# A change to a kernel

A Trainium2 kernel in Tile for eight cores. Each change is traced through the code before it is run; then its result is given, and at the end why.

## The inputs

From the reference program:

~~~python
D_MODEL = 1024
BATCH = 1
SEQ = 512
DEPTH = 1
HEAD_DIM = 64
DSA_GROUPS = ((128, 1), (512, 4), (2048, 16))
DSA_HEADS_PER_GROUP = 4
DSA_HEADS = DSA_HEADS_PER_GROUP * len(DSA_GROUPS)
MOBA_HEADS = 8
MOBA_BLOCK = 256
MOBA_TOPK = 3
MOBA_Q_CHUNK = 64
D_FF = ((8 * D_MODEL // 3 + 127) // 128) * 128
DSA_WIDTH = DSA_HEADS * HEAD_DIM
MOBA_WIDTH = MOBA_HEADS * HEAD_DIM
DSA_OUT = DSA_HEADS_PER_GROUP * HEAD_DIM
IN_WIDTH = 3 * DSA_WIDTH + 3 * MOBA_WIDTH + 2 * D_MODEL
EPS = 1e-6
NEG = -1e30
kernel_name = "hybrid_dilated_moba_macaron"
f32 = jnp.float32
_drawn_inputs = setup_float32
def setup_float32(seed: int = 0) -> dict:
    key = jax.random.key(0)
    ks = jax.random.split(key, 16)
    def dense(k, fan_in, fan_out):
        return jax.random.normal(k, (DEPTH, fan_in, fan_out), f32) * fan_in ** -0.5
    def gain(k):
        return 1.0 + 0.02 * jax.random.normal(k, (DEPTH, D_MODEL), f32)
    return {
        "x": jax.random.normal(ks[0], (BATCH, SEQ, D_MODEL), f32),
        "norm_ffn1": gain(ks[1]),
        "ffn1_gate": dense(ks[2], D_MODEL, D_FF),
        "ffn1_up": dense(ks[3], D_MODEL, D_FF),
        "ffn1_down": dense(ks[4], D_FF, D_MODEL),
        "norm_mix": gain(ks[5]),
        "w_in": dense(ks[6], D_MODEL, IN_WIDTH),
        "w_up_a": dense(ks[7], DSA_OUT, D_MODEL),
        "w_up_b": dense(ks[8], MOBA_WIDTH, D_MODEL),
        "w_out": dense(ks[9], D_MODEL, D_MODEL),
        "norm_ffn2": gain(ks[10]),
        "ffn2_gate": dense(ks[11], D_MODEL, D_FF),
        "ffn2_up": dense(ks[12], D_MODEL, D_FF),
        "ffn2_down": dense(ks[13], D_FF, D_MODEL),
        "norm_final": 1.0 + 0.02 * jax.random.normal(ks[14], (D_MODEL,), f32),
    }
def setup_float32(seed=0):
    import zlib
    import numpy as np
    out = dict(_drawn_inputs(seed))
    spreads = {}
    factors = {'norm_ffn1': 5.979, 'norm_mix': 7.312, 'norm_ffn2': 7.537, 'norm_final': 2.878}
    for name, (base, spread) in spreads.items():
        noise = np.random.default_rng([zlib.crc32(name.encode()), seed]).standard_normal(out[name].shape)
        drawn = base * np.exp(spread * noise) if base else spread * noise
        out[name] = __import__('jax').numpy.asarray(drawn.astype(out[name].dtype))
    for name, factor in factors.items():
        out[name] = (out[name] * factor).astype(out[name].dtype)
    return out
def setup_inputs():
    return {k: jnp.asarray(v).astype(jnp.bfloat16) for k, v in setup_float32(0).items()}
~~~

## The kernel

This version passes the check below.

~~~python
import contextlib
import numpy as np
from concourse import mybir
import concourse.bass as bass
W8 = ("core_a", "core_b", "hbm")
bf = mybir.dt.bfloat16
f16 = mybir.dt.float16
f32 = mybir.dt.float32
AF = mybir.ActivationFunctionType
OP = mybir.AluOpType
AX = mybir.AxisListType
P = 128
FN = (118, 117, 117)
EPS = 1e-6
GROUPS = [list(range(8))]
def input_shard_spec():
    c = (None, None, W8)
    return {
        "ffn1_gate": c, "ffn1_up": c, "ffn1_down": c,
        "ffn2_gate": c, "ffn2_up": c, "ffn2_down": c,
        "w_up_a": c, "w_up_b": c, "w_out": c,
        "norm_mix": (None, W8), "norm_ffn2": (None, W8),
    }
def _tables():
    import ml_dtypes
    NEG = -1e30
    row = np.arange(128)
    r, a = row // 32, row % 32
    mask = np.zeros((4, 128, 512), np.float32)
    for T in range(4):
        qpos = 128 * T + 4 * a + r
        kpos = 128 * (T - 1) + np.arange(256)
        d = qpos[:, None] - kpos[None, :]
        mask[T, :, :256] = np.where((d >= 0) & (d <= 128) & (kpos >= 0)[None, :], 0, NEG)
        H = T // 2
        w = 64 * (H + 1)
        d4 = (32 * T + a)[:, None] - np.arange(w)[None, :]
        mask[T, :, 256:256 + w] = np.where(d4 >= 0, 0, NEG)
        mask[T, :, 256 + w:256 + 2 * w] = np.where((d4 >= 0) & (d4 % 4 == 0), 0, NEG)
    mask = mask.reshape(2, 2, 128, 512).transpose(1, 2, 0, 3).reshape(2, 128, 1024)
    tri = np.where(row[:, None] >= row[None, :], 0, NEG).astype(np.float32)
    cb = np.concatenate([np.eye(128, dtype=np.float32), tri], 1).astype(ml_dtypes.bfloat16)
    pos = np.arange(512)
    rq = pos.reshape(4, 32, 4).transpose(0, 2, 1).reshape(4, 128)
    rk = pos.reshape(128, 4).T.reshape(512)
    qa = np.zeros((8, 4, 3, 256), np.float32)
    ka = np.zeros((8, 4, 3, 640), np.float32)
    am = np.zeros((8, 1, 1024), np.float32)
    for c in range(8):
        j, h = c // 2, c % 2
        am[c, 0, :512] = 2.0 ** -(c + 1)
        am[c, 0, 512:] = pos
        for g in range(3):
            s = np.float32(2.0) ** np.float32(-8.0 * (4 * g + j + 1) / 12)
            hi = np.float32(np.float16(s))
            lo = np.float32(s - hi)
            q = rq[h::2].reshape(256)
            qa[c, 0, g], qa[c, 1, g] = hi, lo
            qa[c, 2, g] = qa[c, 3, g] = -q
            kp = pos if g == 0 else rk
            o = 128 if g == 0 else 0
            ka[c, 0, g, o:o + 512] = ka[c, 1, g, o:o + 512] = kp
            ka[c, 2, g, o:o + 512], ka[c, 3, g, o:o + 512] = hi, lo
    h16 = np.float16
    return (mask.astype(ml_dtypes.bfloat16), cb, qa.reshape(8, 4, 768).astype(h16),
            ka.reshape(8, 4, 1920).astype(h16), am.astype(h16))
def kernel(tc, ins, outs):
    nc = tc.nc
    mask_d, cb_d, qa_d, ka_d, am_d = [nc.inline_tensor(t, name=f"ct{i}") for i, t in enumerate(_tables())]
    out = outs[0][0]
    x_d = ins["x"][0]
    V, S, G, T_, SP = nc.vector, nc.scalar, nc.gpsimd, nc.tensor, nc.sync
    ET = mybir.EngineType
    pid = SP.partition_id()
    pj = pid // 2
    pkv = pj * 64 + (pid % 2) * 768 + 768
    pe_pid = T_.partition_id()
    pe_h = pe_pid % 2
    pe_k = (pe_pid // 2) * 2
    dv_pid = V.partition_id()
    dv_h = dv_pid % 2
    dv_k = (dv_pid // 2) * 2
    dep = mybir.DependencyInfo(mybir.DependencyClass.Sync, mybir.DependencyReason.DATA)
    with contextlib.ExitStack() as st:
        sb = st.enter_context(tc.sbuf_pool(name="sb", bufs=1))
        pp = st.enter_context(tc.psum_pool(name="pp", bufs=8))
        def ps():
            return pp.tile([P, 512], f32, name="ps", tag="ps")
        def t(shape, dt, name):
            return sb.tile(shape, dt, name=name)
        def tmp(name, w=256, dt=f32, bufs=3):
            return sb.tile([P, w], dt, name=name, tag=name, bufs=bufs)
        A = [[t([P, 8, 256], f16, f"A{i}{h}") for i in range(3)] for h in range(2)]
        X1 = t([P, 2, 8, 256], f16, "X1")
        X2 = t([P, 2, 8, 256], f16, "X2")
        h1 = X2
        MGF = t([P, 2, 8, 260], f16, "MGF")
        SS1 = [t([P, 8, 2], f32, f"SS1{h}") for h in range(2)]
        SS2 = [t([P, 8, 2], f32, f"SS2{h}") for h in range(2)]
        YM = [t([64, 8, 256], f16, f"YM{h}") for h in range(2)]
        YA = [t([64, 8, 128], f16, f"YA{h}") for h in range(2)]
        KX = [t([64, 8, 3, 256], f16, f"KX{h}") for h in range(2)]
        shared = KX + A[0] + A[1] + [X1, X2, MGF] + YA + SS1 + SS2 + YM
        cc = st.enter_context(tc.collective(replica_groups=GROUPS, shared_outs=[b[:] for b in shared], sems=32))
        sems = list(cc.sems)
        sent = {}
        def bcast(key, dst, src, repeat="R p f -> S p R f", **kw):
            sem = sems.pop(0)
            if "rearrange" not in kw:
                kw["repeat"] = repeat
            n = cc.remote_dma_broadcast_einops(dst, src, remote_sem=sem, **kw)
            sent[key] = cc.last_trigger
            cc.wait_inc(sem, n, acquire=[dst])
        def load(out_, in_, key=None, after=None):
            d = SP.dma_start(out=out_, in_=in_)
            if after is not None:
                tc.add_manual_dep(d.ins, after.ins.name, dep, reason="paced")
            if key is not None:
                tc.add_manual_dep(d.ins, sent[key].ins.name, dep, reason="paced")
        st.enter_context(tc.manual_schedule(engines={ET.PE, ET.Activation, ET.DVE, ET.SP, ET.Pool}))
        zw = t([P, 512], f16, "zw")
        V.memset(zw[:], 0.0)
        epst = t([P, 1], f32, "epst")
        V.memset(epst[:], EPS)
        ones = t([P, P], f16, "ones")
        G.memset(ones[:], 1.0)
        onesb = t([P, 1], bf, "onesb")
        G.memset(onesb[:], 1.0)
        nhalf = t([P, 2], f32, "nhalf")
        G.memset(nhalf[:], -0.5)
        eps8 = t([P, 8], f32, "eps8")
        G.memset(eps8[:], EPS / 8)
        kD = t([68, 3, 640], f16, "kD")
        vN = t([P, 5, 128], f16, "vN")
        G.memset(kD[0:64, 0, 0:128], 0.0)
        G.memset(vN[:, 0, :], 0.0)
        dum = t([P, 1], f32, "dum")
        S.activation(dum[:], epst[:], AF.Silu)
        def warm(n):
            wps = ps()
            for _ in range(n):
                T_.matmul(wps[:], zw[:, 0:128], zw[:], start=True, stop=True)
        xs = t([P, 4, 1024], bf, "xs")
        xv = x_d.rearrange("(t p) f -> p t f", p=P)
        cb = t([P, 256], bf, "cb")
        grow = t([8, 128], bf, "grow")
        grow2 = t([2, 128], bf, "grow2")
        def wload(name, src, cols=352, tag=None):
            return sb.tile([P, 8, cols], bf, name=name, tag=tag or name), src.rearrange("(a p) f -> p a f", p=P)
        def dload(name, src, key=None, after=None):
            w = sb.tile([P, 8, 3, 128], bf, name=name, tag="wd")
            s_ = src.rearrange("(R f) c -> R f c", R=8)
            load(w[0:117], s_[:, 0:351, :].rearrange("R (p i) c -> p R i c", i=3), key, after)
            load(w[117:118, :, 0:1, :], s_[:, 351:352, :].rearrange("R (p i) c -> p R i c", i=1), key, after)
            return w
        load(xs[:, 0, :], xv[:, 0, :])
        load(cb[:], cb_d[:, :])
        load(xs[:, 1, :], xv[:, 1, :])
        load(grow[:], ins["norm_ffn1"][0].rearrange("(k p) -> k p", p=P))
        wg1, sg1 = wload("wg1", ins["ffn1_gate"][0], tag="wg")
        load(wg1[:], sg1)
        wu1, su1 = wload("wu1", ins["ffn1_up"][0], tag="wu")
        load(wu1[:], su1)
        for i in (2, 3):
            load(xs[:, i, :], xv[:, i, :])
        wd1 = dload("wd1", ins["ffn1_down"][0])
        S.dma_start(out=grow2[0:1, :], in_=ins["norm_mix"][:, :])
        S.dma_start(out=grow2[1:2, :], in_=ins["norm_ffn2"][:, :])
        idb, tri = cb[:, 0:128], cb[:, 128:256]
        id16 = t([P, P], f16, "id16")
        V.tensor_copy(zw[:, 511:512], zw[:, bass.ds(dv_h, 1)])
        id2 = t([P, P], bf, "id2")
        def rsq(out_ap, mse_ap, n):
            G.tensor_tensor(out_ap, mse_ap, nhalf[:, 0:n], OP.pow)
        gall = t([P, 10], f32, "gall")
        ssx = t([P, 8], f32, "ssx")
        rx = t([P, 4], f32, "rx")
        def stat(i, halves=True):
            h = 512
            scr = tmp("scra", 512, bf, 2)
            S.activation(scr[:], xs[:, i, 0:h], AF.Square, scale=1.0 / 32, accum_out=ssx[:, 2 * i:2 * i + 1])
            scr = tmp("scrv", 512, bf, 2)
            V.scalar_tensor_tensor(scr[:], xs[:, i, h:], 1.0 / 1024, xs[:, i, h:], OP.mult, OP.mult, accum_out=ssx[:, 2 * i + 1:2 * i + 2])
            def rest():
                sx = tmp("sx", 1)
                V.scalar_tensor_tensor(sx[:], ssx[:, 2 * i:2 * i + 1], EPS, ssx[:, 2 * i + 1:2 * i + 2], OP.add, OP.add)
                rsq(rx[:, i:i + 1], sx[:], 1)
            return rest
        dgx = {}
        def xdiag(i):
            dgx[i] = tmp("dg", 128, f16)
            V.tensor_scalar_mul(dgx[i][:], id16[:], rx[:, i:i + 1])
        def xpose(i):
            za, zb, zc = ps(), ps(), ps()
            for k in range(8):
                z, c = (za, k) if k < 3 else (zc, 0) if k == 3 else (zb, k - 4)
                T_.matmul(z[:, c * 128:(c + 1) * 128], xs[:, i, k * 128:(k + 1) * 128], dgx[i][:], start=True, stop=True)
            H, o = i // 2, (i % 2) * 128
            for k in range(3):
                S.activation(h1[:, H, k, o:o + 128], za[:, k * 128:(k + 1) * 128], AF.Copy, scale=gall[:, k:k + 1])
            def rest():
                V.tensor_scalar_mul(h1[:, H, 3, o:o + 128], zc[:, 0:128], gall[:, 3:4])
                V.tensor_tensor(h1[:, H, 4:8, o:o + 128], zb[:].rearrange("p (k f) -> p k f", k=4),
                                gall[:, 4:8].unsqueeze(2).to_broadcast([P, 4, 128]), OP.mult)
            return rest
        warm(9)
        stat(0)()
        V.tensor_copy(id16[:], idb)
        zg = ps()
        T_.matmul(zg[:, 0:8], grow[:], idb[0:8, 0:8], start=True, stop=True)
        r1 = stat(1)
        xdiag(0)
        r1()
        V.tensor_copy(gall[:, 0:8], zg[:, 0:8])
        e0 = xpose(0)
        xdiag(1)
        e0()
        xpose(1)()
        V.tensor_scalar_mul(id2[:], idb, 2.0)
        hg = t([P, 1], f32, "hg")
        hg2 = t([P, 1], f32, "hg2")
        def gu_mm(i, H, rhs, w, z, o, c=0, m=256, mid=None):
            n = FN[i]
            for k in range(8):
                T_.matmul(z[0:n, o:o + m], w[:, k, i:352:3], rhs[:, H, k, c:c + m], start=(k == 0), stop=(k == 7))
                if mid and k == 3:
                    mid()
        def gu_out(i, H, z, rb, key):
            n = FN[i]
            a = tmp("a", 256, f16, 4)
            sg = tmp("sg")
            if rb is None:
                S.activation(sg[0:n], z[0:n, 0:256], AF.Silu)
                V.tensor_tensor(a[0:n], sg[0:n], z[0:n, 256:512], OP.mult)
            else:
                gn, un = tmp("gn"), tmp("un")
                r = rb[0:n, H * 256:H * 256 + 256]
                V.tensor_tensor(gn[0:n], z[0:n, 0:256], r, OP.mult)
                S.activation(sg[0:n], gn[0:n], AF.Silu)
                V.tensor_tensor(un[0:n], z[0:n, 256:512], r, OP.mult)
                V.tensor_tensor(a[0:n], sg[0:n], un[0:n], OP.mult)
            bcast((key, H, i), A[H][i][0:n], a[0:n])
        win = ins["w_in"][0].rearrange("(a p) f -> p a f", p=P)
        wA, wB, wC, wD, wE, wGa, wGb = [t([P, 8, 128], bf, n) for n in ("wA", "wB", "wC", "wD", "wE", "wGa", "wGb")]
        def hl(w, o, col, key):
            load(w[:, :, o:o + 64], win[:, :, bass.ds(col, 64)], key)
        M0 = 2304
        hl(wB, 0, pkv, None)
        hl(wB, 64, pkv + 256, None)
        hl(wC, 0, pkv + 512, None)
        hl(wC, 64, pj * 64 + 512, None)
        zz = [ps() for _ in range(3)]
        for q in range(2):
            for i in range(3):
                gu_mm(i, 0, h1, wg1, zz[i], 128 * q, 128 * q, 128)
        for i in (2, 3):
            stat(i)()
        for i in (2, 3):
            xdiag(i)
        gu_mm(0, 0, h1, wu1, zz[0], 256)
        gu_out(0, 0, zz[0], None, "f1")
        gu_mm(1, 0, h1, wu1, zz[1], 256)
        xpose(2)()
        gu_out(1, 0, zz[1], None, "f1")
        gu_mm(2, 0, h1, wu1, zz[2], 256)
        xpose(3)()
        gu_out(2, 0, zz[2], None, "f1")
        zg2 = ps()
        T_.matmul(zg2[:, 0:2], grow2[:], idb[0:2, 0:2], start=True, stop=True)
        V.tensor_copy(gall[:, 8:10], zg2[:, 0:2])
        V.tensor_scalar_mul(hg[:], gall[:, 8:9], 0.5)
        V.tensor_scalar_mul(hg2[:], gall[:, 9:10], 0.5)
        hl(wA, 0, pid * 64 + M0, ("f1", 0, 2))
        hl(wA, 64, pid * 64 + M0 + 512, ("f1", 0, 2))
        hl(wE, 0, pid * 64 + M0 + 1024, ("f1", 0, 2))
        x1 = t([P, 512], f32, "x1")
        x1g2 = t([P, 512], f32, "x1g2")
        sq1 = t([P, 512], bf, "sq1")
        for i in range(3):
            z = ps()
            gu_mm(i, 1, h1, wg1, z, 0)
            gu_mm(i, 1, h1, wu1, z, 256)
            gu_out(i, 1, z, None, "f1")
        def down1(H):
            z = ps()
            for i in range(3):
                n = FN[i]
                for R in range(8):
                    T_.matmul(z[:, 0:256], wd1[0:n, R, i, :], A[H][i][0:n, R, :], start=(i == 0 and R == 0), stop=(i == 2 and R == 7))
                if i == 0:
                    if H == 1:
                        ss1(0)
                    for k in range(2):
                        T_.matmul(z[:, k * 128:(k + 1) * 128], xs[:, 2 * H + k, bass.ds(pe_pid * 128, 128)], id2[:], start=False, stop=False)
            x1g = tmp("x1g", 256, f16, 2)
            S.activation(x1g[:], z[:, 0:256], AF.Copy, scale=hg[:])
            bcast(("x1", H), X1[:, H], x1g[:])
            cs = slice(H * 256, H * 256 + 256)
            S.activation(sq1[:, cs], z[:, 0:256], AF.Square, scale=1.0 / 64)
            def rest():
                V.tensor_scalar_mul(x1[:, cs], z[:, 0:256], 0.5)
                return V.tensor_scalar_mul(x1g2[:, cs], x1[:, cs], gall[:, 9:10])
            return rest
        def ss1(H):
            zs = ps()
            for k in range(2):
                c0 = (2 * H + k) * 128
                T_.matmul(zs[:, k:k + 1], sq1[:, c0:c0 + 128], onesb[:], start=True, stop=True)
            cs1 = tmp("cs1", 2)
            V.tensor_scalar_add(cs1[:], zs[:, 0:2], EPS / 8)
            bcast(("ss1", H), SS1[H][:], cs1[:])
        S.activation(dum[:], epst[:], AF.Exp)
        down1(0)()
        hl(wD, 0, pj * 64, ("f1", 1, 2))
        hl(wD, 64, pj * 64 + 256, ("f1", 1, 2))
        x1rest = down1(1)
        mask = t([P, 2, 512], bf, "mask")
        qD = t([P, 3, 256], f16, "qD")
        qkM = t([P, 1024], f16, "qkM")
        flat = "o p f -> p (o f)"
        load(qkM[64:65, :], am_d[bass.ds(pid, 1), :, :].rearrange(flat))
        load(qD[64:68, :, :], qa_d[bass.ds(pid, 1), :, :].rearrange(flat).rearrange("p (t f) -> p t f", t=3))
        load(kD[64:68, :, :], ka_d[bass.ds(pid, 1), :, :].rearrange(flat).rearrange("p (t f) -> p t f", t=3))
        load(mask[:], mask_d[bass.ds(pid % 2, 1), :, :].rearrange(flat).rearrange("p (t f) -> p t f", t=2))
        wub = t([64, 8, 128], bf, "wub")
        wua = t([64, 4, 128], bf, "wua")
        wo, so = wload("wo", ins["w_out"][0], 128)
        gfr = t([P, 128], bf, "gfr")
        rc1 = t([P, 4], f32, "rc1")
        rb1 = t([P, 512], f32, "rb1")
        vR = t([P, 4, 128], f16, "vR")
        def hs(H, w=256):
            return slice(H * w, H * w + w)
        dgr = {}
        def rdiag(key, r2):
            for k in range(2):
                dgr[key, k] = tmp("dgr", 128, f16, 4)
                V.tensor_scalar_mul(dgr[key, k][:], id16[:], r2[:, k:k + 1])
        def rrow(key, zr):
            for k in range(2):
                T_.matmul(zr[:, k * 128:(k + 1) * 128], ones[:], dgr[key, k][:], start=True, stop=True)
        def rstd1a(H):
            sst = tmp("sst", 2)
            V.tensor_reduce(sst[:], SS1[H][:].rearrange("p r k -> p k r"), AX.X, OP.add)
            rsq(rc1[:, 2 * H:2 * H + 2], sst[:], 2)
        def rstd1b(H):
            zr = ps()
            rrow((1, H), zr)
            S.copy(rb1[:, hs(H)], zr[:, 0:256])
        def proj(w, z, H):
            for k in range(8):
                T_.matmul(z, w[:, k, :], X1[:, H, k, :], start=(k == 0), stop=(k == 7))
        def projD(H):
            z = ps()
            for k in range(8):
                T_.matmul(z[:, 0:128], wD[:, k, :], X1[:, H, k, bass.ds(pe_h * 128, 128)], start=(k == 0), stop=(k == 7))
            return z
        def projT(w, H):
            z = ps()
            proj(w, z[:, 0:256], H)
            return z
        def projE(H):
            z = ps()
            for b in range(2):
                for k in range(8):
                    T_.matmul(z[:, b * 64:(b + 1) * 64], X1[:, H, k, b * 128:(b + 1) * 128], wE[:, k, 0:64], start=(k == 0), stop=(k == 7))
            return z
        def evA(z, H):
            V.tensor_tensor(qkM[0:64, 512 + H * 256:768 + H * 256], z[64:128, 0:256], rb1[64:128, hs(H)], OP.mult)
            V.scalar_tensor_tensor(qkM[0:64, hs(H)], z[0:64, 0:256], 0.125, rb1[0:64, hs(H)], OP.mult, OP.mult)
        def evE(z, H):
            for b in range(2):
                S.activation(vN[:, 1 + 2 * H + b, 0:64], z[:, b * 64:(b + 1) * 64], AF.Copy, scale=rc1[:, 2 * H + b:2 * H + b + 1])
        def evKV(zB, zC, H):
            kv = tmp("kv", 768, f16, 2)
            kvv = kv[0:64].rearrange("p (g f) -> p g f", g=3)
            rr = "p (b r) -> p r b"
            V.tensor_tensor(kvv[:, 0, :], zB[0:64, 0:256], rb1[0:64, hs(H)], OP.mult)
            for g, z, o in ((1, zB, 64), (2, zC, 0)):
                last = V.tensor_tensor(kvv[:, g, :].rearrange("p (r b) -> p r b", r=4), z[o:o + 64, 0:256].rearrange(rr, r=4),
                                rb1[o:o + 64, hs(H)].rearrange(rr, r=4), OP.mult)
            bcast(("kv", H), KX[H][:], kvv, repeat="R p g f -> S p R g f")
            return last
        pra = "p (a r) -> p r a"
        par = "p (r a) -> p r a"
        def evQ(zC, zD, H):
            dyn = bass.ds(H * 256 + dv_h * 128, 128)
            V.scalar_tensor_tensor(qD[0:64, 2, hs(H, 128)].rearrange(par, r=4), zC[64:128, bass.ds(dv_h * 128, 128)].rearrange(pra, r=4),
                                   0.125, rb1[64:128, dyn].rearrange(pra, r=4), OP.mult, OP.mult)
            for g in range(2):
                V.scalar_tensor_tensor(qD[0:64, g, hs(H, 128)].rearrange(par, r=4), zD[g * 64:g * 64 + 64, 0:128].rearrange(pra, r=4),
                                       0.125, rb1[g * 64:g * 64 + 64, dyn].rearrange(pra, r=4), OP.mult, OP.mult)
        def kx(g, o, n, H):
            return KX[H][:, bass.ds(pe_k + 1, 1), g, o:o + n].rearrange("p o f -> p (o f)")
        def kcopy(H):
            src = KX[H][:, bass.ds(dv_k, 1), :, :].rearrange("p o g f -> p (o g) f")
            V.tensor_copy(kD[0:64, 0, 128 + H * 256:384 + H * 256], src[:, 0, :])
            V.tensor_copy(kD[0:64, 1:3, 0:512].rearrange("p g (r b) -> p g r b", r=4)[:, :, :, hs(H, 64)],
                          src[:, 1:3, :].rearrange("p g (r b) -> p g r b", r=4))
        def vres(H):
            z, z2 = ps(), ps()
            for r in range(4):
                for g in (1, 2):
                    T_.matmul(z[0:64, r * 128 + (g - 1) * 64:r * 128 + g * 64], kx(g, r * 64, 64, H),
                              id16[0:64, 0:64], start=True, stop=True)
            for b in range(2):
                T_.matmul(z2[:, b * 64:(b + 1) * 64], kx(0, b * 128, 128, H), id16[0:64, 0:64], start=True, stop=True)
            def rest():
                S.copy(vR[hs(H, 64), :, :].rearrange("p r f -> p (r f)"), z[0:64, :])
            V.tensor_copy(vN[:, 1 + 2 * H:3 + 2 * H, 64:128], z2[:, 0:128].rearrange("p (b f) -> p b f", b=2))
            return rest
        sm, rs, nm = t([P, 6], f32, "sm"), t([P, 6], f32, "rs"), t([P, 6], f32, "nm")
        pr, dgs = {}, {}
        def smax(c, z):
            V.tensor_reduce(nm[:, c:c + 1], z, AX.X, OP.max, negate=True)
        def sexp(c, z, n):
            pr[c] = tmp("pr", 512, f16, 6)
            S.activation(pr[c][:, 0:n], z, AF.Exp, bias=nm[:, c:c + 1], accum_out=sm[:, c:c + 1])
        def sdiag(c):
            V.reciprocal(rs[:, c:c + 1], sm[:, c:c + 1])
            dgs[c] = tmp("dgs", 128, f16, 6)
            V.tensor_scalar_mul(dgs[c][:], id16[:], rs[:, c:c + 1])
        pM = t([P, 4, 512], f16, "pM")
        pD = t([P, 2, 512], f16, "pD")
        def scoreM(q, z):
            n = 128 * (q + 1)
            T_.matmul(z, qkM[0:65, q * 128:(q + 1) * 128], qkM[0:65, 512:512 + n], start=True, stop=False)
            T_.matmul(z[:, n - 128:n], idb, tri, start=False, stop=True)
        def scoreD(z, H):
            w = 64 * (H + 1)
            T_.matmul(z[:, 0:256 + 2 * w], idb, mask[:, H, 0:256 + 2 * w], start=True, stop=False)
            T_.matmul(z[:, 0:256], qD[0:68, 0, hs(H, 128)], kD[0:68, 0, bass.ds(pe_h * 128 + H * 256, 256)], start=False, stop=False)
            for g in (1, 2):
                for r in range(4):
                    T_.matmul(z[32 * r:32 * r + 32, 256 + (g - 1) * w:256 + g * w], qD[0:68, g, H * 128 + 32 * r:H * 128 + 32 * r + 32],
                              kD[0:68, g, r * 128:r * 128 + w], start=False, stop=(g == 2), tile_position=(0, 32 * r))
        def ptM(q, z, o):
            for b in range(q + 1):
                T_.matmul(z[:, o + b * 128:o + (b + 1) * 128], pr[q][:, b * 128:(b + 1) * 128], dgs[q][:], start=True, stop=True)
        def ptD(H):
            w, c, z = 64 * (H + 1), 4 + H, ps()
            for b in range(2):
                T_.matmul(z[:, b * 128:(b + 1) * 128], pr[c][:, b * 128:(b + 1) * 128], dgs[c][:], start=True, stop=True)
            for b in range(2):
                T_.matmul(z[0:w, 256 + b * 128:384 + b * 128], pr[c][:, 256 + b * w:256 + (b + 1) * w], dgs[c][:], start=True, stop=True)
            if H:
                S.copy(pD[:, 1, :], z[:])
            else:
                V.tensor_copy(pD[:, 0, 0:256], z[:, 0:256])
                S.copy(pD[0:64, 0, 256:512], z[0:64, 256:512])
        ym = [t([64, 256], f16, f"ym{h}") for h in range(2)]
        yd = [t([64, 128], f16, f"yd{h}") for h in range(2)]
        vNf = vN[:].rearrange("p b f -> p (b f)")
        def pvM(H):
            z = ps()
            q0, n = 2 * H, 2 * H + 2
            for b in range(n):
                o = 128 if b == n - 1 else 0
                T_.matmul(z[0:64, o:256], vN[:, 1 + b, 0:64], pM[:, b, q0 * 128 + o:q0 * 128 + 256], start=(b == 0), stop=(b == n - 1))
            V.tensor_copy(ym[H][:], z[0:64, 0:256])
            bcast(("ym", H), YM[H][:], ym[H][:])
        def pvD(H):
            w, z = 64 * (H + 1), ps()
            for b in range(2):
                T_.matmul(z[0:64, 0:128], vNf[:, bass.ds(pe_h * 128 + H * 256 + 128 * b + 64, 64)], pD[:, H, b * 128:(b + 1) * 128],
                          start=(b == 0), stop=False)
            for g in (1, 2):
                for r in range(4):
                    T_.matmul(z[0:64, 32 * r:32 * r + 32], vR[0:w, r, (g - 1) * 64:g * 64],
                              pD[0:w, H, 128 + 128 * g + 32 * r:128 + 128 * g + 32 * r + 32], start=False, stop=(g == 2 and r == 3))
            cp = S.copy(yd[H][:].rearrange(pra, r=4), z[0:64, 0:128].rearrange(par, r=4))
            bcast(("yd", H), YA[H][:], yd[H][:])
            return cp
        gz = [t([P, 2, 256], f32, f"gz{h}") for h in range(2)]
        def gates(H):
            z = ps()
            proj(wGa, z[:, 0:256], H)
            proj(wGb, z[:, 256:512], H)
            return z
        def evG(z, H):
            V.tensor_tensor(gz[H][:], z[:].rearrange("p (t f) -> p t f", t=2), rb1[:, hs(H)].unsqueeze(1).to_broadcast([P, 2, 256]), OP.mult)
            S.activation(gz[H][:], gz[H][:], AF.Tanh, scale=0.5)
        x2 = t([P, 512], f32, "x2")
        sq2 = t([P, 512], bf, "sq2")
        rb2 = t([P, 512], f32, "rb2")
        x2d = t([P, 512], f16, "x2d")
        def upb(H):
            zb = ps()
            for c in range(8):
                T_.matmul(zb[:, 0:256], wub[:, c, :], YM[H][:, c, :], start=(c == 0), stop=(c == 7))
            m1 = tmp("m1")
            V.scalar_tensor_tensor(m1[:], gz[H][:, 1, :], 1.0, zb[:, 0:256], OP.add, OP.mult)
            return m1
        def upa(H, m1):
            za = ps()
            m2, mg = tmp("m2"), tmp("mg", 256, f16)
            for q in range(2):
                for j in range(4):
                    T_.matmul(za[:, q * 128:(q + 1) * 128], wua[:, j, :], YA[H][:, 2 * j + q, :], start=(j == 0), stop=(j == 3))
            V.scalar_tensor_tensor(m2[:], gz[H][:, 0, :], 1.0, za[:, 0:256], OP.add, OP.mult)
            V.tensor_tensor(mg[:], m1[:], m2[:], OP.add)
            bcast(("mg", H), MGF[:, H, :, 0:256], mg[:])
        def wout(H):
            zo = ps()
            for k in range(8):
                T_.matmul(zo[:, 0:256], wo[:, k, :], MGF[:, H, k, 0:256], start=(k == 0), stop=(k == 7))
            x2g = tmp("x2g", 256, f16)
            r = V.scalar_tensor_tensor(x2g[:], zo[:, 0:256], hg2[:], x1g2[:, hs(H)], OP.mult, OP.add)
            bcast(("x2", H), X2[:, H], x2g[:])
            V.scalar_tensor_tensor(x2[:, hs(H)], zo[:, 0:256], 0.5, x1[:, hs(H)], OP.mult, OP.add)
            S.activation(sq2[:, hs(H)], x2[:, hs(H)], AF.Square, scale=1.0 / 32)
            return r
        def ss2(H):
            zc = ps()
            for k in range(2):
                T_.matmul(zc[:, k:k + 1], sq2[:, (2 * H + k) * 128:(2 * H + k + 1) * 128], onesb[:], start=True, stop=True)
            cs2 = tmp("cs2", 2)
            V.tensor_scalar_add(cs2[:], zc[:, 0:2], EPS / 8)
            bcast(("ss2", H), SS2[H][:], cs2[:])
            V.tensor_scalar_mul(x2d[:, hs(H)], x2[:, hs(H)], 2.0)
        rc2 = t([P, 4], f32, "rc2")
        def rstd2a(H):
            ss2t = tmp("ss2t", 2)
            V.tensor_reduce(ss2t[:], SS2[H][:].rearrange("p r k -> p k r"), AX.X, OP.add)
            rsq(rc2[:, 2 * H:2 * H + 2], ss2t[:], 2)
        def rstd2b(H):
            zr2 = ps()
            rrow((2, H), zr2)
            V.tensor_copy(rb2[:, hs(H)], zr2[:, 0:256])
        def gu2(H, i, mid=None):
            z = ps()
            gu_mm(i, H, X2, wg2, z, 0)
            gu_mm(i, H, X2, wu2, z, 256, mid=mid)
            return z
        zB = projT(wB, 0)
        rstd1a(0)
        x1done = x1rest()
        ss1(1)
        load(wGa[:], win[:, :, bass.ds(pid * 128 + 3840, 128)], after=x1done)
        zC = projT(wC, 0)
        rdiag((1, 0), rc1[:, 0:2])
        rstd1b(0)
        zA = projT(wA, 0)
        kv0 = evKV(zB, zC, 0)
        load(wGb[:], win[:, :, bass.ds(pid * 128 + 4864, 128)], after=kv0)
        load(wub[:], ins["w_up_b"][0].rearrange("(c p) f -> p c f", p=64))
        load(wua[:], ins["w_up_a"][0].rearrange("(c p) f -> p c f", p=64))
        zD = projD(0)
        zE = projE(0)
        rstd1a(1)
        evA(zA, 0)
        rdiag((1, 1), rc1[:, 2:4])
        evQ(zC, zD, 0)
        evE(zE, 0)
        zB = projT(wB, 1)
        rstd1b(1)
        zs01 = ps()
        scoreM(0, zs01[:, 0:128])
        scoreM(1, zs01[:, 128:384])
        smax(0, zs01[:, 0:128])
        smax(1, zs01[:, 128:384])
        sexp(0, zs01[:, 0:128], 128)
        sexp(1, zs01[:, 128:384], 256)
        zC = projT(wC, 1)
        zA = projT(wA, 1)
        kv1 = evKV(zB, zC, 1)
        load(wo[:], so, after=kv1)
        wg2, sg2 = wload("wg2", ins["ffn2_gate"][0], tag="wg")
        load(wg2[:], sg2)
        kcopy(0)
        evA(zA, 1)
        vres(0)()
        zd0 = ps()
        scoreD(zd0, 0)
        smax(4, zd0[:, 0:384])
        sexp(4, zd0[:, 0:384], 384)
        sdiag(0)
        sdiag(1)
        zD = projD(1)
        zE = projE(1)
        evQ(zC, zD, 1)
        evE(zE, 1)
        sdiag(4)
        zG = ps()
        proj(wGa, zG[:, 0:256], 0)
        zt = ps()
        ptM(0, zt, 0)
        ptM(1, zt, 128)
        S.copy(pM[:, 0, 0:128], zt[:, 0:128])
        S.copy(pM[:, 0:2, 128:256], zt[:, 128:384].rearrange("p (b f) -> p b f", f=128))
        ptD(0)
        zs2, zs3 = ps(), ps()
        scoreM(2, zs2[:, 0:384])
        smax(2, zs2[:, 0:384])
        sexp(2, zs2[:, 0:384], 384)
        kcopy(1)
        proj(wGb, zG[:, 256:512], 0)
        pvM(0)
        yd0 = pvD(0)
        wu2, su2 = wload("wu2", ins["ffn2_up"][0], tag="wu")
        load(wu2[:], su2, after=yd0)
        load(gfr[:], ins["norm_final"][bass.ds(pid * 128, 128)].partition_broadcast(P))
        evG(zG, 0)
        scoreM(3, zs3[:])
        smax(3, zs3[:])
        sexp(3, zs3[:], 512)
        vr1 = vres(1)
        sdiag(2)
        zd1 = ps()
        scoreD(zd1, 1)
        smax(5, zd1[:])
        sexp(5, zd1[:], 512)
        vr1()
        sdiag(3)
        m1 = upb(0)
        sdiag(5)
        upa(0, m1)
        zt2, zt3 = ps(), ps()
        ptM(3, zt3, 0)
        S.copy(pM[:, 0:4, 384:512], zt3[:].rearrange("p (b f) -> p b f", f=128))
        ptM(2, zt2, 0)
        V.tensor_copy(pM[:, 0:3, 256:384], zt2[:, 0:384].rearrange("p (b f) -> p b f", f=128))
        ptD(1)
        zG = ps()
        proj(wGa, zG[:, 0:256], 1)
        pvM(1)
        pvD(1)
        xg = wout(0)
        wd2 = dload("wd2", ins["ffn2_down"][0], after=xg)
        proj(wGb, zG[:, 256:512], 1)
        evG(zG, 1)
        S.activation(dum[:], epst[:], AF.Silu)
        m1 = upb(1)
        ss2(0)
        upa(1, m1)
        z20 = gu2(0, 0)
        rstd2a(0)
        rdiag((2, 0), rc2[:, 0:2])
        z21 = gu2(0, 1)
        wout(1)
        rstd2b(0)
        gu_out(0, 0, z20, rb2, "f2")
        def mid():
            ss2(1)
            gu_out(1, 0, z21, rb2, "f2")
        z22 = gu2(0, 2, mid)
        gu_out(2, 0, z22, rb2, "f2")
        z20 = gu2(1, 0)
        rstd2a(1)
        rdiag((2, 1), rc2[:, 2:4])
        z21 = gu2(1, 1)
        rstd2b(1)
        gu_out(0, 1, z20, rb2, "f2")
        gu_out(1, 1, z21, rb2, "f2")
        msg = t([P, 4, 130], bf, "msg")
        FIN = MGF[:].rearrange("p h r f -> p (h r f)").bitcast(f32).rearrange("p (t r f) -> p t r f", t=4, r=8)
        def down2(tl, z, pieces):
            H, q = tl // 2, tl % 2
            if 0 in pieces:
                T_.matmul(z[:, 0:128], x2d[:, tl * 128:(tl + 1) * 128], id16[:], start=True, stop=False)
            for i in pieces:
                n = FN[i]
                for R in range(8):
                    T_.matmul(z[:, 0:128], A[H][i][0:n, R, q * 128:(q + 1) * 128], wd2[0:n, R, i, :], start=False, stop=(i == 2 and R == 7))
        def send(tl, z):
            junk = tmp("junk", 128, bf, 2)
            S.activation(junk[:], z[:, 0:128], AF.Square, scale=1.0 / 64, accum_out=msg[:, tl, 128:130].bitcast(f32))
            V.scalar_tensor_tensor(msg[:, tl, 0:128], z[:, 0:128], 0.5, gfr[:], OP.mult, OP.mult)
            bcast(("fin", tl), FIN[:, tl], msg[:, tl].bitcast(f32))
        def finalA(tl):
            sf, rf = tmp("sf", 1), tmp("rf", 1, bufs=4)
            sj = tmp("sj", 8)
            V.scalar_tensor_tensor(sj[:], FIN[:, tl, :, 64:65].rearrange("p r o -> p (r o)"), 1.0, eps8[:], OP.mult, OP.add, accum_out=sf[:])
            rsq(rf[:], sf[:], 1)
            return rf
        def finalB(tl, rf):
            fv = FIN[:, tl].bitcast(bf)
            o = xs[:, tl, :]
            ov = o.rearrange("p (r f) -> p r f", r=8)
            V.tensor_scalar_mul(ov[:, 0:5], fv[:, 0:5, 0:128], rf[:])
            S.activation(ov[:, 5:8], fv[:, 5:8, 0:128], AF.Copy, scale=rf[:])
            SP.dma_start(out=out[tl * 128:(tl + 1) * 128, :], in_=o)
        zf = [ps() for _ in range(2)]
        down2(0, zf[0], (0, 1, 2))
        z22 = gu2(1, 2)
        send(0, zf[0])
        gu_out(2, 1, z22, rb2, "f2")
        down2(1, zf[1], (0, 1, 2))
        send(1, zf[1])
        finalB(0, finalA(0))
        zf += [ps() for _ in range(2)]
        for tl in (2, 3):
            down2(tl, zf[tl], (0, 1))
        for tl in (2, 3):
            down2(tl, zf[tl], (2,))
            send(tl, zf[tl])
        rf1 = finalA(1)
        rf2 = finalA(2)
        finalB(1, rf1)
        rf3 = finalA(3)
        finalB(2, rf2)
        finalB(3, rf3)
~~~

## The check

Each version is built for the chip and then run in the instruction-level simulator with its race detector on. The run must end, and the outputs must be finite and agree with the reference within bounds. A version can fail by a data race, a semaphore race, a deadlock, NaN or inf, wrong values, a read of memory that it has not written, or a refusal by the build. The simulator fills memory that was never written with NaN and refuses most reads of bytes that still belong to an earlier tile. Tile gives a tile its slot at its first write; tiles of one tag take their slots in the order in which the code first writes them, while other ready work may be reordered; a deadlock over slots is found when the kernel is built. The race detector takes semaphore waits and drains, with what follows from them, as order. Queue order serves between TensorE's matmuls and transposes, except in the row-tile case below; on another engine it does not order a compute instruction's write after an earlier compute instruction's read, whatever the distance. It also counts as data races, when nothing orders them, two engines on one PSUM bank and 32-partition quadrant, reads included; two matmuls from different row tiles of one tiling mode into one bank and quadrant; and two Pool instructions in which different Q7 cores both read or both write the same 16 partitions, the cores being counted from each operand's start partition. A wait on an engine's compute instruction covers its earlier compute instructions. Most reads of SBUF or PSUM bytes last written under another tensor's name are refused, padding included.

## Change 1, to the kernel above

~~~diff
--- before.py
+++ after.py
@@ -10,7 +10,8 @@
 OP = mybir.AluOpType
 AX = mybir.AxisListType
 P = 128
-FN = (118, 117, 117)
+NJ, J0 = (8, 7, 7), (0, 8, 15)
+FN = (128, 112, 112)
 EPS = 1e-6
 GROUPS = [list(range(8))]
 def input_shard_spec():
@@ -90,20 +91,21 @@
             return sb.tile(shape, dt, name=name)
         def tmp(name, w=256, dt=f32, bufs=3):
             return sb.tile([P, w], dt, name=name, tag=name, bufs=bufs)
-        A = [[t([P, 8, 256], f16, f"A{i}{h}") for i in range(3)] for h in range(2)]
+        A = [[t([P, NJ[i], 256], f16, f"A{i}{h}") for i in range(3)] for h in range(2)]
         X1 = t([P, 2, 8, 256], f16, "X1")
         X2 = t([P, 2, 8, 256], f16, "X2")
         h1 = X2
         MGF = t([P, 2, 8, 260], f16, "MGF")
         SS1 = [t([P, 8, 2], f32, f"SS1{h}") for h in range(2)]
         SS2 = [t([P, 8, 2], f32, f"SS2{h}") for h in range(2)]
-        YM = [t([64, 8, 256], f16, f"YM{h}") for h in range(2)]
+        YM = [t([P, 4, 256], f16, f"YM{h}") for h in range(2)]
         YA = [t([64, 8, 128], f16, f"YA{h}") for h in range(2)]
         KX = [t([64, 8, 3, 256], f16, f"KX{h}") for h in range(2)]
         shared = KX + A[0] + A[1] + [X1, X2, MGF] + YA + SS1 + SS2 + YM
         cc = st.enter_context(tc.collective(replica_groups=GROUPS, shared_outs=[b[:] for b in shared], sems=32))
         sems = list(cc.sems)
         sent = {}
+        SPLIT = "R (a j) f -> S (R a) j f"
         def bcast(key, dst, src, repeat="R p f -> S p R f", **kw):
             sem = sems.pop(0)
             if "rearrange" not in kw:
@@ -148,10 +150,8 @@
         def wload(name, src, cols=352, tag=None):
             return sb.tile([P, 8, cols], bf, name=name, tag=tag or name), src.rearrange("(a p) f -> p a f", p=P)
         def dload(name, src, key=None, after=None):
-            w = sb.tile([P, 8, 3, 128], bf, name=name, tag="wd")
-            s_ = src.rearrange("(R f) c -> R f c", R=8)
-            load(w[0:117], s_[:, 0:351, :].rearrange("R (p i) c -> p R i c", i=3), key, after)
-            load(w[117:118, :, 0:1, :], s_[:, 351:352, :].rearrange("R (p i) c -> p R i c", i=1), key, after)
+            w = sb.tile([P, 22, 128], bf, name=name, tag="wd")
+            load(w[:], src.rearrange("(p j) c -> p j c", j=22), key, after)
             return w
         load(xs[:, 0, :], xv[:, 0, :])
         load(cb[:], cb_d[:, :])
@@ -222,7 +222,7 @@
         def gu_mm(i, H, rhs, w, z, o, c=0, m=256, mid=None):
             n = FN[i]
             for k in range(8):
-                T_.matmul(z[0:n, o:o + m], w[:, k, i:352:3], rhs[:, H, k, c:c + m], start=(k == 0), stop=(k == 7))
+                T_.matmul(z[0:n, o:o + m], w[:, k, :].rearrange("p (a j) -> p a j", j=22)[:, :, J0[i]:J0[i] + NJ[i]], rhs[:, H, k, c:c + m], start=(k == 0), stop=(k == 7))
                 if mid and k == 3:
                     mid()
         def gu_out(i, H, z, rb, key):
@@ -239,7 +239,7 @@
                 S.activation(sg[0:n], gn[0:n], AF.Silu)
                 V.tensor_tensor(un[0:n], z[0:n, 256:512], r, OP.mult)
                 V.tensor_tensor(a[0:n], sg[0:n], un[0:n], OP.mult)
-            bcast((key, H, i), A[H][i][0:n], a[0:n])
+            bcast((key, H, i), A[H][i][:], a[0:n], SPLIT, sizes={"a": 16})
         win = ins["w_in"][0].rearrange("(a p) f -> p a f", p=P)
         wA, wB, wC, wD, wE, wGa, wGb = [t([P, 8, 128], bf, n) for n in ("wA", "wB", "wC", "wD", "wE", "wGa", "wGb")]
         def hl(w, o, col, key):
@@ -284,9 +284,8 @@
         def down1(H):
             z = ps()
             for i in range(3):
-                n = FN[i]
-                for R in range(8):
-                    T_.matmul(z[:, 0:256], wd1[0:n, R, i, :], A[H][i][0:n, R, :], start=(i == 0 and R == 0), stop=(i == 2 and R == 7))
+                for j in range(NJ[i]):
+                    T_.matmul(z[:, 0:256], wd1[:, J0[i] + j, :], A[H][i][:, j, :], start=(i == 0 and j == 0), stop=(i == 2 and j == 6))
                 if i == 0:
                     if H == 1:
                         ss1(0)
@@ -322,7 +321,7 @@
         load(qD[64:68, :, :], qa_d[bass.ds(pid, 1), :, :].rearrange(flat).rearrange("p (t f) -> p t f", t=3))
         load(kD[64:68, :, :], ka_d[bass.ds(pid, 1), :, :].rearrange(flat).rearrange("p (t f) -> p t f", t=3))
         load(mask[:], mask_d[bass.ds(pid % 2, 1), :, :].rearrange(flat).rearrange("p (t f) -> p t f", t=2))
-        wub = t([64, 8, 128], bf, "wub")
+        wub = t([P, 4, 128], bf, "wub")
         wua = t([64, 4, 128], bf, "wua")
         wo, so = wload("wo", ins["w_out"][0], 128)
         gfr = t([P, 128], bf, "gfr")
@@ -458,7 +457,7 @@
                 o = 128 if b == n - 1 else 0
                 T_.matmul(z[0:64, o:256], vN[:, 1 + b, 0:64], pM[:, b, q0 * 128 + o:q0 * 128 + 256], start=(b == 0), stop=(b == n - 1))
             V.tensor_copy(ym[H][:], z[0:64, 0:256])
-            bcast(("ym", H), YM[H][:], ym[H][:])
+            bcast(("ym", H), YM[H][:], ym[H][:], SPLIT, sizes={"a": 16})
         def pvD(H):
             w, z = 64 * (H + 1), ps()
             for b in range(2):
@@ -486,8 +485,8 @@
         x2d = t([P, 512], f16, "x2d")
         def upb(H):
             zb = ps()
-            for c in range(8):
-                T_.matmul(zb[:, 0:256], wub[:, c, :], YM[H][:, c, :], start=(c == 0), stop=(c == 7))
+            for c in range(4):
+                T_.matmul(zb[:, 0:256], wub[:, c, :], YM[H][:, c, :], start=(c == 0), stop=(c == 3))
             m1 = tmp("m1")
             V.scalar_tensor_tensor(m1[:], gz[H][:, 1, :], 1.0, zb[:, 0:256], OP.add, OP.mult)
             return m1
@@ -543,7 +542,7 @@
         zA = projT(wA, 0)
         kv0 = evKV(zB, zC, 0)
         load(wGb[:], win[:, :, bass.ds(pid * 128 + 4864, 128)], after=kv0)
-        load(wub[:], ins["w_up_b"][0].rearrange("(c p) f -> p c f", p=64))
+        load(wub[:], ins["w_up_b"][0].rearrange("(p c) f -> p c f", c=4))
         load(wua[:], ins["w_up_a"][0].rearrange("(c p) f -> p c f", p=64))
         zD = projD(0)
         zE = projE(0)
@@ -659,9 +658,8 @@
             if 0 in pieces:
                 T_.matmul(z[:, 0:128], x2d[:, tl * 128:(tl + 1) * 128], id16[:], start=True, stop=False)
             for i in pieces:
-                n = FN[i]
-                for R in range(8):
-                    T_.matmul(z[:, 0:128], A[H][i][0:n, R, q * 128:(q + 1) * 128], wd2[0:n, R, i, :], start=False, stop=(i == 2 and R == 7))
+                for j in range(NJ[i]):
+                    T_.matmul(z[:, 0:128], A[H][i][:, j, q * 128:(q + 1) * 128], wd2[:, J0[i] + j, :], start=False, stop=(i == 2 and j == 6))
         def send(tl, z):
             junk = tmp("junk", 128, bf, 2)
             S.activation(junk[:], z[:, 0:128], AF.Square, scale=1.0 / 64, accum_out=msg[:, tl, 128:130].bitcast(f32))
~~~

### Trace

1. The diff, hunk by hunk.
 - Constants: `FN` becomes (128, 112, 112); new `NJ` = (8, 7, 7) and `J0` = (0, 8, 15).
 - `A[H][i]` goes from [P, 8, 256] to [P, NJ[i], 256]; `YM[H]` from [64, 8, 256] to [P, 4, 256]; a new pattern string `SPLIT`.
 - `dload`: tile [P, 22, 128], tag `wd`, one DMA in place of two.
 - `gu_mm`: the stationary slice becomes a two-level pattern (16 by NJ[i]).
 - `gu_out`: the broadcast goes to the whole of `A[H][i]` with `SPLIT` and `sizes={"a": 16}`.
 - `down1`: loops over j with K = 128.
 - `wub`: [P, 4, 128], with its load rearranged.
 - `pvM`: broadcast of `ym` with `SPLIT`.
 - `upb`: four matmuls with K = 128.
 - `down2`: loops over j like `down1`.

2. Widths. D_FF is (2730 + 127) // 128 * 128 = 2816, so a core has 352 gate and up columns, and 352 = 16 * 22. `NJ` sums to 22 and `J0` gives 0..7, 8..14, 15..21, with no gap or overlap. 16 * NJ is 128, 112, 112, which agrees with `FN`.

3. `gu_mm`: `w[:, k, :].rearrange("p (a j) -> p a j", j=22)[:, :, J0[i]:J0[i] + NJ[i]]`. For i = 0 the columns are 22a + 0..7, 128 of them. For i = 1, 22a + 8..14, and for i = 2, 22a + 15..21, 112 each. The last column is 22 * 15 + 21 = 351, in bounds. PSUM partition a * NJ + (j - J0) receives local feature 22a + j. Output `z[0:n]` has the same n.
 Is the stationary operand legal? Its partitions come from dim 0, the later dims are element steps 22 and 1, and the type is bf16 with 2-byte alignment. The Trainium skill's SBUF page describes an operand as a start plus step/count pairs in a 4-D layout, so two free levels fit the encoding. It spells out no separate build rule for such a weight pattern, and the printed lines break none.

4. PSUM bits. In the first half, `zz[i]` takes gate columns 0..127, then 128..255, then up at 256. Each run has `start=(k == 0)` and ends at k = 7 before the next starts in that bank, so a clear costs no open group. With n = 112 the quadrant of partitions 96..127 is touched with 112..127 unwritten; `gu_out` reads only `[0:n]`. Nothing unwritten is read.

5. `gu_out`: `a`, `sg`, `gn`, `un` are [P, 256] tiles, and n = 128 is the full height. `rb2` is written on all partitions by `rstd2b`. Every operand starts at partition 0. This closes.

6. The broadcast. The call is `bcast((key, H, i), A[H][i][:], a[0:n], SPLIT, sizes={"a": 16})`. `SPLIT` is taken as `repeat`, `kw` holds only `sizes`, and `"rearrange" not in kw` holds, so the pattern reaches the collective as `repeat`.
 The source has partition a * NJ + j. The destination is (R a) j f, partition 16R + a, slot j. For sender 0, rows 0..15; sender 3, 48..63; sender 7, 112..127. Eight senders fill 128 partitions by NJ by 256 elements, exactly the shape of A[H][i]. No two senders overlap.

7. Does the source side step partitions in a later dim? If split as (a, j, f), a steps NJ partitions and j steps one. The Trainium skill's DMA page warns that an SBUF DMA pattern whose non-leading dim steps whole partitions builds but mis-addresses, and advises separate DMAs. Whether the helper emits such a pattern, keeps the source as n plain rows, or issues one DMA per j is inside `remote_dma_broadcast_einops`, whose lines are left out. The same holds for its acceptance of `sizes` and of R inside the partition dim. The printed lines request a consistent mapping; this stays an open risk, not a finding.

8. Semaphores. Broadcasts: f1 6, ss1 2, x1 2, kv 2, ym 2, yd 2, mg 2, x2 2, ss2 2, f2 6, fin 4, which is 32 against `sems=32`. Each pops its own semaphore, and the wait uses the n returned by the same call, so a different number of DMAs would be counted by the helper. `acquire=[dst]` now names the full A or YM tile, covering every byte later read.

9. Down weights. `src.rearrange("(p j) c -> p j c", j=22)` puts row 22p + j at partition p, slot j. The global feature of A's row p = 16R + a is 352R + 22a + j = 22p + j. For p = 0, j = 0: row 0 on both. For p = 53 (R 3, a 5), j = 9: 1056 + 110 + 9 = 1175 = 22 * 53 + 9. For p = 127, j = 21: 2464 + 330 + 21 = 2815. They match, and the one DMA writes all 128 partitions, so K = 128 reads no unwritten row.

10. `down1` loop. i = 0, j = 0 has start. After j = 7 the two `xs` matmuls add with start False into columns 0..127 and 128..255, both written already. i = 1 uses slots 8..14, i = 2 uses 15..21, with stop at j == 6, its last trip. `down2`: `x2d` with `id16` starts, the pieces follow, and stop falls at i 2, j 6; `(0, 1)` then `(2,)` for tiles 2 and 3 keeps one open group per bank. All have K = 128, so no different row tiles arise.

11. Reuse of `wd` and A. Tag `wd` has one slot; `wd2` is first written after `wd1`, and Tile's tracking orders its load after the readers in `down1`. Could a remote f2 write land on A while another core reads its f1 contents? A core sends f2 only after `X2` from every core; those depend on `x1`, hence on that core's `down1`. The changed layout does not shorten that chain.

12. `YM`. `ym[H]` is [64, 256], and 64 = 16 * 4, so j runs 0..3 and d = 4a + j. The destination partition is 16R + a. `w_up_b` has 512 rows, and `"(p c) f -> p c f", c=4` puts row 4p + c at partition p. Head R, dim d is row 64R + 4a + j = 4(16R + a) + j. For R = 7, a = 15, j = 3: 511, the last. `upb` runs c = 0..3 with stop at 3; all 512 products are summed once, and all 128 partitions are written by `load(wub[:], ...)` and the broadcast.

13. Does any other reader keep the old layout? `wg2` and `wu2` go through the same `gu_mm`; `YA` and `wua` keep K = 64 on both sides; `KX`, `MGF` and `FIN` are untouched. No remaining `wd1` or `wd2` use has the R index. Space shrinks: A by 1024 bytes per half, YM by 2048 each, `wd` by 512, `wub` by 1024.

14. Weighing. Index maps, accumulation flags, semaphore count and coverage all agree. The riskiest new access is the `SPLIT` broadcast, closed as far as it is printed by the identity 352R + 22a + j = 22(16R + a) + j against the `"(p j) c -> p j c"` load. What remains is how the helper lowers the partition split, which could show as a refusal or as wrong values, and the two-level weight pattern. The forecast is a pass, with that reservation.

Verdict before the run: it passes the check (chance of passing: 70 in 100).

### Result

The version was refused by the build.

~~~text
AssertionError: matmul: the stationary operand (lhsT) lowers to [[2816, 128], [22, 16], [1, 8]], which must be a [K, M] pattern with exactly one free dimension (got 3 dims including the partition dim); slice or rearrange lhsT so its free dims merge (the compiler back end: "RHS AP can only have one free dimension")
~~~

## Trying a fix

The message refuses `lhsT` in `gu_mm`. Its [2816, 128] is the partition dim: `w` holds 8 * 352 = 2816 elements per row. Its [22, 16] and [1, 8] are a and j for i = 0, where `NJ[0]` is 8. Columns 22a + j do not merge, since 16 runs of 8 lie 22 apart; i = 1 and 2 have the same slip with runs of 7. The changed `T_.matmul` line in `gu_mm` set it off. A repair must give 128, 112 and 112 columns at one step. Contiguous columns from 16 * `J0[i]` do so, but partition 16R + a, slot `J0[i]` + j then means row 352R + 16 * `J0[i]` + a * `NJ[i]` + j, so `dload` must follow. Steps 352 and `NJ[i]` do not merge over R and a, hence one load per i and R.

~~~diff
--- before.py
+++ after.py
@@ -152,5 +152,9 @@
         def dload(name, src, key=None, after=None):
             w = sb.tile([P, 22, 128], bf, name=name, tag="wd")
-            load(w[:], src.rearrange("(p j) c -> p j c", j=22), key, after)
+            for i in range(3):
+                for R in range(8):
+                    r0 = 352 * R + 16 * J0[i]
+                    load(w[16 * R:16 * R + 16, J0[i]:J0[i] + NJ[i], :],
+                         src[r0:r0 + FN[i], :].rearrange("(a j) c -> a j c", j=NJ[i]), key, after)
             return w
         load(xs[:, 0, :], xv[:, 0, :])
@@ -223,5 +227,5 @@
             n = FN[i]
             for k in range(8):
-                T_.matmul(z[0:n, o:o + m], w[:, k, :].rearrange("p (a j) -> p a j", j=22)[:, :, J0[i]:J0[i] + NJ[i]], rhs[:, H, k, c:c + m], start=(k == 0), stop=(k == 7))
+                T_.matmul(z[0:n, o:o + m], w[:, k, 16 * J0[i]:16 * J0[i] + n], rhs[:, H, k, c:c + m], start=(k == 0), stop=(k == 7))
                 if mid and k == 3:
                     mid()
~~~

The stationary slice is now one run of 128 or 112 columns, ending at 240 + 112 = 352. The 24 loads per down weight cover 128 partitions by 22 slots and name the rows that the broadcast delivers; the last is 2464 + 240 + 15 * 7 + 6 = 2815. New risks are the many loads behind one matmul and, hidden until now, how the helper takes the partition split in `SPLIT`. The second weighs more; a pass is somewhat likelier than not. Chance of passing: 64 in 100.

The patched version passed the check.

The run confirms the one-step weight slice and the matching row order, and that the check takes `SPLIT` and the 24 loads; the patched version was not run on a chip. The patch cures the fault for the check and keeps K = 128. It gives up the single load per down weight. The step mismatch named just before "hence one load per i and R" does not show that 24 is the fewest possible.

## Why change 1 failed

The deciding rule comes from the message: outside `perf_mode=DoubleRow`, a matmul's stationary operand may have exactly one free dimension once its pattern is lowered. Before the change, `w[:, k, i:352:3]` kept to it, with a single free dim of step 3. The build applies the rule to the pattern alone, so a consistent map from columns to down-weight rows could not save the split view.

On a chip. The build refuses this version, so no program exists and nothing reaches a chip.

The trace in hindsight. Step 3 went wrong. It wrote out the right pattern, "element steps 22 and 1", and then passed it because "two free levels fit the encoding" of a general engine operand, adding that "the printed lines break none". The 4-D layout was taken to settle a matmul's stationary side, which it does not. The printed code offered a hint: every stationary operand in the passing kernel has one mergeable free dim.

Step 14 ranked the `SPLIT` broadcast as riskiest and named the weight pattern only as a leftover reservation. The patched version keeps `SPLIT` and passes the check, so the helper accepts the call and delivers the requested mapping in the simulator; which of the lowerings listed in step 7 it uses is still not shown. The mapping in step 9 was right for the failing version's layout, and the counts in steps 2 and 8 hold on recount.

To carry over. When a change gives a matmul's stationary operand a split column view, write out its step/count pairs and check that the free dims merge into one; the general 4-D operand layout does not establish that lhsT may have two.
